# A change to a kernel

A Trainium2 kernel in Tile. Each change is traced through the code before it is run; then its result is given, and at the end why.

## The reference

~~~python
import math
import jax, jax.numpy as jnp
from jax import lax
import numpy as np
D_MODEL = 1024
BATCH = 1
SEQ = 2048
DEPTH = 1
GLA_HEADS = 4
GLA_DK = 64
GLA_DV = 128
GLA_QK_WIDTH = GLA_HEADS * GLA_DK
GLA_WIDTH = GLA_HEADS * GLA_DV
GATE_RANK = 16
GATE_NORMALIZER = 16.0
CHUNK = 64
CONV_WIDTH = D_MODEL // 2
CONV_GROUPS = 8
CONV_K = 3
MIX_WIDTH = GLA_WIDTH + CONV_WIDTH
D_FF = int(math.ceil(8 * D_MODEL / 3 / 256) * 256)
NORM_EPS = 1e-6
COL_Q = GLA_QK_WIDTH
COL_K = GLA_QK_WIDTH
COL_V = GLA_WIDTH
COL_G = GLA_WIDTH
COL_A = GATE_RANK
COL_CB = CONV_WIDTH
COL_CC = CONV_WIDTH
COL_CH = CONV_WIDTH
IN_COLS = COL_Q + COL_K + COL_V + COL_G + COL_A + COL_CB + COL_CC + COL_CH
kernel_name = "hymba_gla_shortconv_block"
def rmsnorm(x, g):
    xf = x.astype(jnp.float32)
    y = xf * lax.rsqrt(jnp.mean(xf * xf, axis=-1, keepdims=True) + NORM_EPS)
    return (y * g.astype(jnp.float32)).astype(x.dtype)
def gla_chunked(q, k, v, log_a):
    bsz, seq, heads, dk = q.shape
    dv = v.shape[-1]
    n_chunks = seq // CHUNK
    def to_chunks(t):
        return t.astype(jnp.float32).reshape(bsz, n_chunks, CHUNK, heads, t.shape[-1]).transpose(1, 0, 3, 2, 4)
    q, k, v, log_a = to_chunks(q), to_chunks(k), to_chunks(v), to_chunks(log_a)
    b = jnp.cumsum(log_a, axis=-2)
    b_last = b[..., -1:, :]
    q_i = q * jnp.exp(b)
    k_i = k * jnp.exp(-b)
    k_s = k * jnp.exp(b_last - b)
    causal = jnp.tril(jnp.ones((CHUNK, CHUNK), dtype=bool))
    scores = jnp.einsum('nbhck,nbhsk->nbhcs', q_i, k_i)
    scores = jnp.where(causal, scores, 0.0)
    o_intra = jnp.einsum('nbhcs,nbhsv->nbhcv', scores, v)
    chunk_kv = jnp.einsum('nbhsk,nbhsv->nbhkv', k_s, v)
    chunk_decay = jnp.exp(b_last[..., 0, :])
    def step(state, inp):
        dec, kv_c = inp
        return dec[..., None] * state + kv_c, state
    state0 = jnp.zeros((bsz, heads, dk, dv), jnp.float32)
    _, state_prev = lax.scan(step, state0, (chunk_decay, chunk_kv))
    o_inter = jnp.einsum('nbhck,nbhkv->nbhcv', q_i, state_prev)
    o = o_intra + o_inter
    return o.transpose(1, 0, 3, 2, 4).reshape(bsz, seq, heads, dv)
def causal_depthwise_conv(u, w):
    seq = u.shape[1]
    u_pad = jnp.pad(u, ((0, 0), (CONV_K - 1, 0), (0, 0)))
    y = w[0] * u_pad[:, 0:seq]
    for j in range(1, CONV_K):
        y = y + w[j] * u_pad[:, j:j + seq]
    return y
def setup_inputs(seed: int = 0) -> dict:
    key = jax.random.key(seed)
    ks = jax.random.split(key, 16)
    f32 = jnp.float32
    n = lambda k, shape, scale: (jax.random.normal(k, shape, f32) * scale)
    return {
        "x": n(ks[0], (BATCH, SEQ, D_MODEL), 1.0),
        "norm1_g": 1.0 + n(ks[1], (DEPTH, D_MODEL), 0.02),
        "w_in": n(ks[2], (DEPTH, D_MODEL, IN_COLS), D_MODEL ** -0.5),
        "w_gate_up": n(ks[3], (DEPTH, GATE_RANK, GLA_QK_WIDTH), GATE_RANK ** -0.5),
        "b_gate": n(ks[4], (DEPTH, GLA_QK_WIDTH), 0.01),
        "gla_norm_g": 1.0 + n(ks[5], (DEPTH, GLA_DV), 0.02),
        "conv_w": n(ks[6], (DEPTH, CONV_K, CONV_WIDTH), CONV_K ** -0.5),
        "w_out": n(ks[7], (DEPTH, MIX_WIDTH, D_MODEL), MIX_WIDTH ** -0.5),
        "norm2_g": 1.0 + n(ks[8], (DEPTH, D_MODEL), 0.02),
        "w_ffn_gate": n(ks[9], (DEPTH, D_MODEL, D_FF), D_MODEL ** -0.5),
        "w_ffn_up": n(ks[10], (DEPTH, D_MODEL, D_FF), D_MODEL ** -0.5),
        "w_ffn_down": n(ks[11], (DEPTH, D_FF, D_MODEL), D_FF ** -0.5),
        "norm_f_g": 1.0 + n(ks[12], (D_MODEL,), 0.02),
    }
def reference(x, norm1_g, w_in, w_gate_up, b_gate, gla_norm_g, conv_w, w_out,
              norm2_g, w_ffn_gate, w_ffn_up, w_ffn_down, norm_f_g):
    bsz, seq, _ = x.shape
    splits = np.cumsum([COL_Q, COL_K, COL_V, COL_G, COL_A, COL_CB, COL_CC])
    for l in range(DEPTH):
        h = rmsnorm(x, norm1_g[l])
        proj = h @ w_in[l]
        p_q, p_k, p_v, p_g, p_a, c_b, c_c, c_h = jnp.split(proj, splits, axis=-1)
        q = p_q.reshape(bsz, seq, GLA_HEADS, GLA_DK) * (GLA_DK ** -0.5)
        k = p_k.reshape(bsz, seq, GLA_HEADS, GLA_DK)
        v = p_v.reshape(bsz, seq, GLA_HEADS, GLA_DV)
        gate_logits = (p_a @ w_gate_up[l] + b_gate[l]).astype(jnp.float32)
        log_a = (jax.nn.log_sigmoid(gate_logits) / GATE_NORMALIZER).reshape(bsz, seq, GLA_HEADS, GLA_DK)
        o = gla_chunked(q, k, v, log_a)
        o = rmsnorm(o, gla_norm_g[l]).astype(x.dtype)
        o = o * jax.nn.silu(p_g.reshape(bsz, seq, GLA_HEADS, GLA_DV))
        o_gla = o.reshape(bsz, seq, GLA_WIDTH)
        u = c_c * c_h
        o_conv = c_b * causal_depthwise_conv(u, conv_w[l])
        mixed = jnp.concatenate([o_gla, o_conv], axis=-1) @ w_out[l]
        x = x + mixed
        h2 = rmsnorm(x, norm2_g[l])
        ffn = (jax.nn.silu(h2 @ w_ffn_gate[l]) * (h2 @ w_ffn_up[l])) @ w_ffn_down[l]
        x = x + ffn
    return rmsnorm(x, norm_f_g)
_drawn_inputs = setup_inputs
def setup_inputs(seed=0):
    import zlib
    import numpy as np
    out = dict(_drawn_inputs(seed))
    spreads = {}
    factors = {'b_gate': 8.0, 'gla_norm_g': 6.834, 'norm2_g': 4.98, 'norm_f_g': 2.887}
    for name, (base, spread) in spreads.items():
        noise = np.random.default_rng([zlib.crc32(name.encode()), seed]).standard_normal(out[name].shape)
        drawn = base * np.exp(spread * noise) if base else spread * noise
        out[name] = __import__('jax').numpy.asarray(drawn.astype(out[name].dtype))
    for name, factor in factors.items():
        out[name] = (out[name] * factor).astype(out[name].dtype)
    return out
~~~

## The kernel

This version passes the check below. Parts that the changes do not touch are left out, as marked.

~~~python
from contextlib import ExitStack, contextmanager
from collections import deque
from itertools import chain
import concourse.bass as bass
import concourse.tile as tile
from concourse import mybir
from concourse._compat import with_exitstack
from concourse.masks import make_identity
F32 = mybir.dt.float32
F32R = mybir.dt.float32r
U32 = mybir.dt.uint32
I32 = mybir.dt.int32
AF = mybir.ActivationFunctionType
ALU = mybir.AluOpType
PSUM = bass.MemoryType.PSUM
DRAM = bass.MemoryType.DRAM
P = 128
D = 1024
SEQ = 2048
PB = 512
NB = SEQ // PB
KD = D // P
PT = PB // P
HEADS = 4
DFF = 2816
NF = DFF // P
GROUPS = (0, 2, 5, 8)
LAST_GROUP = GROUPS[-1]
EARLY = 7
EPS = 1e-6
PRODUCTS = [
# ... lines 32 to 34 left out
LATER = ("B21", "T3", "B22", "T4")
WHOLE = ("T3", "B22", "T4")
C_G1, C_G2, C_GF, C_BG, C_GN, C_CW = 0, 8, 16, 24, 26, 27
N_SMALL = 39
@with_exitstack
def tile_hymba_block(ctx, tc, x, xt, win, wa, wgu, wout, wffn, wdown, wdown_first, small, out):
    nc = tc.nc
    act, dve, pool, pe = nc.scalar, nc.vector, nc.gpsimd, nc.tensor
    def pool_of(name, bufs, **kw):
        return ctx.enter_context(tc.tile_pool(name=name, bufs=bufs, **kw))
    const = pool_of("const", 1)
    opp = pool_of("opp", 28)
    rawp = pool_of("rawp", 2)
    wqp = pool_of("wqp", 4)
    tp = pool_of("tp", 9)
    tiny = pool_of("tiny", 2)
    ps = pool_of("ps", 8, space=PSUM)
    dram = pool_of("dram", 1, space=DRAM)
    mixing = ExitStack()
    mixer = mixing.enter_context(tc.tile_pool(name="mixer", bufs=1))
    mtiny = mixing.enter_context(tc.tile_pool(name="mtiny", bufs=2))
    bx = [mixing.enter_context(tc.tile_pool(name="bx", bufs=11)), None]
    ident = const.tile([P, P], F32, name="ident")
    make_identity(nc, ident)
    ones = const.tile([P, P], F32, name="ones")
    dve.memset(ones[:], 1.0)
    mask = mixer.tile([P, 2, P], F32, name="mask")
    dve.memset(mask[:], 1.0)
    pool.affine_select(
        out=mask[:], in_=mask[:], compare_op=ALU.is_ge, fill=0.0, base=0,
        pattern=[[0, 2], [1, P]], channel_multiplier=-1,
    )
    one_t = ones[:, 0:1]
    eps = const.tile([P, 1], F32, name="eps")
    dve.memset(eps[:], EPS)
    sml = const.tile([P, N_SMALL], F32, name="sml")
    nc.sync.dma_start(sml[:], small)
    wgu_sb = mixer.tile([96, 256], F32R, name="wgu_sb")
    wa_sb = mixer.tile([P, 23 * 32], F32R, name="wa_sb")
    dve.memset(wa_sb[:].bitcast(F32), 0.0)
    scores = mixer.tile([P, HEADS, P], F32, name="scores")
    dve.memset(scores[:], 0.0)
    carry = mixer.tile([P, HEADS, P], F32, name="carry")
    state = [mixer.tile([P, P], F32, name=f"state{i}") for i in range(2)]
    halo = mixer.tile([P, 4, 2], F32, name="halo")
    dve.memset(halo[:], 0.0)
    def scratch(name, n):
        return [
            [dram.tile([P, PB], F32, name=f"{name}{b}_{i}") for i in range(n)] for b in range(NB)
        ]
    def made_ahead(name, n):
        return dram.tile([P, PB] if n in WHOLE else [P, 2, PB], F32, name=name)
    s_kq, s_d, s_v, s_g = scratch("sk", 4), scratch("sd", 2), scratch("sv", 4), scratch("sg", 4)
    s_x1 = scratch("sx", KD)
    s_mix = [[dram.tile([P, 2, PB], F32, name=f"sm{b}_{k}") for k in range(4)] for b in range(NB)]
    s_gla = [dram.tile([P, HEADS, 2, PB], F32, name=f"sgla{b}") for b in range(NB)]
    s_act = [
        [
            {
                n: made_ahead(f"sa{half}_{m}_{n}", n)
                for n in ("B11", "B12", "B21", "B22", "T1", "T2", "T3", "T4")
            }
            for m in range(NF // 2)
        ]
        for half in range(2)
    ]
    s_h2 = {n: [dram.tile([P, PB], F32, name=f"sf{n}_{k}") for k in range(4)] for n in LATER}
# ... lines 102 to 107 left out
    def col(c):
        return sml[:, c : c + 1]
    def bank(name="mm"):
        return ps.tile([P, PB], F32, name=name, tag="mm")
    def tt(name):
        return tp.tile([P, PB], F32, name=name, tag="t")
    def bt(name, shape=(P, PB)):
        return bx[0].tile(list(shape), F32, name=name, tag="b")
    def load(dst, src):
        return nc.sync.dma_start(dst, src)
    def store(dst, src):
        return nc.sync.dma_start(dst, src)
    last_hi, last_lo, raw_loads = [], [], []
    last_out = []
    second_weights, unit_splits, unsplit = [], [], []
    @contextmanager
    def behind(marks):
        with ExitStack() as stack:
            for m in marks:
                stack.enter_context(tc.issue_after(m.ins))
            yield
    def split(src, hi, lo):
        last_hi[:] = [act.activation(hi, src, AF.Copy)]
        last_lo[:] = [dve.tensor_tensor(lo, src, hi.bitcast(F32), ALU.subtract)]
        return last_lo[0]
    def rsqrt(y, v, l, y0):
        act.activation(l, v, AF.Ln)
        e = act.activation(y0, l, AF.Exp, scale=-0.5)
        newton(y, v, l, y0)
        return e
    def newton(y, v, l, y0):
        dve.tensor_tensor(l, y0, y0, ALU.mult)
        dve.scalar_tensor_tensor(l, l, -0.5, v, ALU.mult, ALU.mult)
        dve.scalar_tensor_tensor(y, l, 1.5, y0, ALU.add, ALU.mult)
    def column_rstd(ssq, n, rb=None):
        rb = ssq if rb is None else rb
        tot = bank("tot")
        pe.matmul(tot[:], ones[:], ssq[:], start=True, stop=True)
        finish_rstd(rb, tot, n)
        return rb
    def position_rstd(n, *sums, into=()):
        s, rb = bank("rs"), bank("rb_ps")
        tot, v, l = [s[:, i * PT : (i + 1) * PT] for i in range(3)]
        y = tiny.tile([P, PT], F32, name="py", tag="py")[:]
# ... lines 152 to 163 left out
        for dst in (rb, *into):
# ... lines 165 to 167 left out
    def rsqrt_by_exponent(v, l, y):
        li = l.bitcast(I32)
        dve.tensor_scalar(li, v.bitcast(I32), 1, None, ALU.arith_shift_right)
        dve.tensor_scalar(y.bitcast(I32), li, -1, 0x5F3759DF, ALU.mult, ALU.add)
        for _ in range(3):
            dve.tensor_tensor(l, v, y, ALU.mult)
            dve.scalar_tensor_tensor(l, l, -0.5, y, ALU.mult, ALU.mult)
            dve.scalar_tensor_tensor(y, l, 1.5, y, ALU.add, ALU.mult)
    last_rep = []
    def finish_rstd(v, tot, n, rb=None):
        l, y0 = bt("l"), bt("y0")
        act.activation(l[:], tot[:], AF.Ln, bias=eps[:], scale=1.0 / n)
        act.activation(y0[:], l[:], AF.Exp, scale=-0.5)
        dve.tensor_scalar(v[:], tot[:], 1.0 / n, EPS, ALU.mult, ALU.add)
        newton((v if rb is None else rb)[:], v[:], l[:], y0[:])
    background = []
    pace, ahead, hurry = [0], [], []
    def step():
        while background:
            try:
                next(background[0])
                return
            except StopIteration:
                background.pop(0)
    def tick():
        pace[0] += 1
        if pace[0] % 2 == 0 or hurry:
            step()
        elif ahead and pace[0] % 4 == 1:
            next(ahead[0], None)
    def in_turn(one, *others):
        for other in others:
            for _ in other:
                yield
                if next(one, True) is None:
                    yield
        yield from one
    def unhurried():
        hurry.clear()
        yield
    def pause(n):
        for _ in range(n):
            yield
    def drain_background(until=lambda: False):
        while background and not until():
            step()
    def split_op(src):
        o = opp.tile([P, 2, PB], F32R, name="op", tag="op")
        split(src, o[:, 0, :], o[:, 1, :])
        return o
    def no_operands():
        return {b: [] for _, b in PRODUCTS}
    def combine(src, g, rb, put):
        order = [kj for k in range(4) for kj in ((k, 0), (k, 1), (k + 4, 1), (k + 4, 0))]
        ahead = deque()
        def fetch():
            if order:
                k, j = order.pop(0)
                h = bt("h")
                load(h[:], src(k, j))
                ahead.append((k, j, h))
        def quad():
            k, j, h = ahead.popleft()
            fetch()
            return scaled(col(g + k), rb[j], h)
# ... lines 233 to 257 left out
    def build_first(quad, w):
        ops = {b: [] for _, b in PRODUCTS}
# ... lines 260 to 262 left out
        def weight(n, i, *marks):
            with ExitStack() as stack:
                for m in (last_exp[0], *marks):
                    stack.enter_context(tc.issue_after(m.ins))
                w[n] = weight_quarter(first_raw[0][:, i, :])
        weight("A11", 0, last_copy[0])
        los.append(last_lo[0])
        for j in range(2):
            for r in range(2):
                o[r, j] = bank()
            for k in range(KD):
# ... lines 274 to 277 left out
                x = opp.tile([P, 2, PB], F32R, name="op", tag="op")
# ... lines 279 to 296 left out
        def differences(wanted):
            for n, y, a, b in (
                ("T1", (0, 0), (0, 1), (0, 0)), ("T2", (0, 0), (4, 1), (0, 0)),
                ("T3", (0, 1), (4, 1), (0, 1)), ("T4", (0, 0), (4, 0), (0, 0)),
            ):
                for k in range(4 if n in wanted else 0):
                    yy, aa, bb = [h[k + dk, j] for dk, j in (y, a, b)]
                    with tc.issue_after(los[-1].ins):
                        dve.tensor_tensor(yy[:], aa[:], bb[:], ALU.subtract)
                    o = opp.tile([P, 2, PB], F32R, name="op", tag="op")
                    ops[n].append(o)
                    if n == "T4":
                        unsplit.append((yy, o))
                    else:
                        with behind(second_weights):
                            split(yy[:], o[:, 0, :], o[:, 1, :])
        return ops, [(r, j, o[r, j], True) for j in range(2) for r in range(2)], differences
    def plain_unit(src, ops, differences):
        raw = raw_weights(src)
        us, columns = [], (("B11", "B21"), ("B12", "B22"))
        w = [weight_quarter(raw[:, i, :]) for i in (0, 1, 3, 2)]
        second_weights[:] = last_hi + last_lo
        differences(("T1", "T2", "T3"))
        for r in range(2):
            for j in range(2):
                o = bank()
                for i, n in enumerate(columns[j]):
                    for k in range(4):
                        product_step(o, w[2 * r + i], ops[n], k, i == 0)
                    tick()
                us.append((r, j, settled(o, True), False))
        return us
    halves = []
    def weight_quarter(src):
        n = src.shape[-1]
        if halves:
            h = halves.pop()
        else:
            h = wqp.tile([P, 2, PB], F32R, name="wq", tag="wq")
            if n == PB // 2:
                halves.append(h[:, :, n:])
            h = h[:, :, 0:n]
        split(src, h[:, 0, :], h[:, 1, :])
        return h
    def raw_weights(src):
        n = src.shape[-1]
        raw = rawp.tile([P, 4 * PB], F32, name="raw", tag="raw")[:, 0 : 4 * n]
        raw = raw.rearrange("p (a n) -> p a n", a=4)
        raw_loads.append(load(raw, src))
        return raw
    def unit_weights(src, raw=None):
        raw = raw_weights(src) if raw is None else raw
        n = src.shape[-1]
        a11, a12, a22, a21 = [raw[:, i, :] for i in range(4)]
        s1 = rawp.tile([P, PB], F32, name="s1", tag="s1", bufs=1)[:, 0:n]
        w = {"A11": weight_quarter(a11)}
        pool.tensor_tensor(s1, a21, a22, ALU.add)
        pool.tensor_tensor(a21, a11, a21, ALU.subtract)
        pool.tensor_tensor(a11, s1, a11, ALU.subtract)
        w["S1"] = weight_quarter(s1)
        w["S2"] = weight_quarter(a11)
        w["A12"] = weight_quarter(a12)
        w["S3"] = weight_quarter(a21)
        pool.tensor_tensor(a12, a12, a11, ALU.subtract)
        w["S4"] = weight_quarter(a12)
        w["A22"] = weight_quarter(a22)
        halves.clear()
        return w
    def product_step(o, w, op, k, first):
        n = len(op)
        c = slice(k * P, (k + 1) * P)
        wh, wl = w[:, 0, c], w[:, 1, c]
        xh, xl = op[k][:, 0, :], op[k][:, 1, :]
        pe.matmul(o[:], wh, xh, start=first and k == 0, stop=False, skip_group_check=True)
        pe.matmul(o[:], wh, xl, start=False, stop=False, skip_group_check=True)
        return pe.matmul(o[:], wl, xh, start=False, stop=k == n - 1, skip_group_check=True)
    def unit(src, ops, into=None, onto=None, raw=None):
        w = unit_weights(src, raw)
        unit_splits[:] = last_hi + last_lo
        with behind(unit_splits):
            for y, o in unsplit:
                split(y[:], o[:, 0, :], o[:, 1, :])
        unsplit.clear()
        def mul(i, o=None):
            first = o is None
            o = bank() if first else o
            n, m = PRODUCTS[i]
            for k in range(len(ops[m])):
                product_step(o, w[n], ops[m], k, first)
            tick()
            return o
        def plus(t, o):
            dve.tensor_tensor(t[:], o[:], t[:], ALU.add)
            return t
        def copied(name, o, at):
            if onto is not None:
                return plus(onto[at], o)
            t = tt(name) if into is None else into[at]
            last_out[:] = [act.activation(t[:], o[:], AF.Copy)]
            return t
        oa = mul(0)
        c11 = copied("c11", oa, (0, 0))
        ob = mul(1)
        c22 = copied("c22", ob, (1, 1))
        mul(2, oa)
        c12 = copied("c12", oa, (0, 1))
        plus(c11, mul(3))
        mul(4, oa)
        plus(c22, oa)
        mul(5, ob)
        plus(c12, ob)
        mul(6, oa)
        if into is not None or onto is not None:
            copied("c21", oa, (1, 0))
        return [(0, 0, c11, False), (1, 1, c22, False), (0, 1, c12, False), (1, 0, oa, True)]
    def settled(c, in_psum):
        if not in_psum:
            return c
        s = tt("c11")
        act.activation(s[:], c[:], AF.Copy)
        return s
    last_silu = []
    def silu(c, in_psum):
        s = tt("sg") if in_psum else c
        last_silu[:] = [act.activation(s[:], c[:], AF.Silu)]
        return s
    def row_stats(b):
        ssq = mtiny.tile([P, PT, 2], F32, name="ssq", tag="ssq")
        def fetch(t):
            xs = [bt("xn") for _ in range(2)]
            for e, xn in enumerate(xs):
                r0 = b * PB + t * P
                load(xn[:], x[r0 : r0 + P, e * PB : (e + 1) * PB])
            return xs
# ... lines 431 to 442 left out
    def rows_rstd(ssq, tables=True):
        v, l, y0 = [mtiny.tile([P, PT], F32, name=n, tag=n) for n in ("msq", "rl", "ry")]
# ... lines 445 to 462 left out
    def row_squares(t):
        act.activation(rows[t], rows[t], AF.Square, accum_out=squares[1][:, t, 0:1])
    def first_loads():
        raw = rawp.tile([P, 4, PB], F32, name="raw", tag="raw")
        first_raw[:] = [raw]
        xrs = {}
        for b in range(2):
            squares[b] = mtiny.tile([P, PT, 2], F32, name="ssq", tag="ssq")
            for t in range(PT):
                xrs[b, t] = opp.tile([P, 2 * PB], F32, name="xr", tag="op")
# ... lines 473 to 484 left out
        q2 = opp.tile([P, 2, PB], F32, name="q", tag="op")
# ... lines 486 to 502 left out
        ssq = squares[0]
# ... lines 504 to 507 left out
    def scaled(g, rb, h, into=None):
        y = h if into is None else into
        last_scaled[:] = [dve.scalar_tensor_tensor(y[:], h[:], g, rb[:], ALU.mult, ALU.mult)]
        return y
    def gate_weights():
        raw = bt("wa", (P, KD, 32))
        load(raw[:], wa)
        top = wa_sb[:, 0 : 12 * 32].rearrange("p (k e c) -> p k e c", e=6, c=16)
        low = wa_sb[:, 12 * 32 : 20 * 32].rearrange("p (k e c) -> p k e c", e=4, c=16)
        r0, r1 = raw[:, 0:4, 0:16], raw[:, 4:8, 0:16]
        with behind(second_weights):
            split(r0, top[:, :, 2, :], top[:, :, 3, :])
            split(r0, top[:, :, 4, :], top[:, :, 5, :])
            split(r1, low[:, :, 2, :], low[:, :, 3, :])
        yield
    def build_h():
        def quad(k, j):
            in_psum = j == 0 and k >= 4
            return scaled(
                col(C_G1 + k), rbs["copy" if in_psum else j], raws[j, k],
                tt("h") if in_psum else None,
            )
        return build_first(quad, first_weights)
    def h1_ahead():
        def put(n, k, h):
            if n in WHOLE:
                store(s_h1[n][k][:], h[:])
                return
            hi, lo = [bx[0].tile([P, PB], F32R, name=e, tag="b") for e in ("hi", "lo")]
            split(h[:], hi[:], lo[:])
            for e, y in enumerate((hi, lo)):
                store(s_h1[n][k][:, e, :], y[:].bitcast(F32))
# ... lines 540 to 543 left out
    def load_pairs(src):
        ops = no_operands()
        for _, n in PRODUCTS:
            ops[n] = [(load_whole if n in WHOLE else load_pair)(p) for p in src[n]]
        return ops
    def load_whole(src):
        o = opp.tile([P, 2, PB], F32R, name="op", tag="op")
        load(o[:, 1, :].bitcast(F32), src[:])
        split(o[:, 1, :].bitcast(F32), o[:, 0, :], o[:, 1, :])
        return o
    def load_pair(src):
        o = opp.tile([P, 2, PB], F32R, name="op", tag="op")
        load(o[:].bitcast(F32), src[:])
        return o
    def second_factor():
        low = slice(64, 96)
        factor = carry.rearrange("p h c -> p (h c)")
        with tc.issue_after(last_hi[0].ins):
            act.activation(wgu_sb[:], factor[0:96, 0:256], AF.Copy)
        dve.tensor_tensor(
            wgu_sb[low, :], factor[low, 0:256], wgu_sb[low, :].bitcast(F32), ALU.subtract
        )
        dve.memset(carry[:], 0.0)
    def gate(half, ops):
        a = bank("a_ps")
        names = "B11", "T1", "B21", "B22"
        for n in names:
            for k in range(4):
                q = {"B11": 3 * k + 1, "T1": 3 * k, "B21": 2 * k + 13, "B22": 2 * k + 12}[n]
                w = wa_sb[:, 32 * q : 32 * q + P]
                for e in range(2):
                    pe.matmul(
                        a[:], w, ops[n][k][:, e, :], start=(n, k, e) == ("B11", 0, 0),
                        stop=n == "B22" and k == 3 and e == 1, skip_group_check=True,
                    )
        stacks = []
        if half == 0:
            second_factor()
        for j in range(2):
            stack = bx[0].tile([96, PB], F32R, name="a_sb", tag="b")
            r, low = [slice(32 * n, 32 * n + 32) for n in (j, 1 - j)]
            act.activation(stack[r, :], a[r, :], AF.Copy)
            act.activation(stack[64:96, :], a[r, :], AF.Copy)
            dve.tensor_tensor(stack[low, :], a[r, :], stack[r, :].bitcast(F32), ALU.subtract)
            stacks.append(stack)
        yield
        for j in range(2):
            small = decays[2 * half + j] = [
                mtiny.tile([P, 2, PT], F32, name=n, tag=n, bufs=4) for n in ("em", "dn", "el")
            ]
            for i in range(2):
                z = bank("z")
                pe.matmul(
                    z[:], wgu_sb[:, i * P : (i + 1) * P], stacks[j][:], start=True, stop=True
                )
                forget_gate(2 * half + j, i, z, *small)
                yield
# ... lines 601 to 618 left out
    def in_proj(half, ops, first=None, differences=None):
        def units():
            for u in range(12):
                with ExitStack() as stack:
                    if half == 0 and u == 1:
                        stack.enter_context(tc.issue_after(last_load[0].ins))
                    if half or u > 1:
                        us = unit(win[u], ops)
                    else:
                        us = plain_unit(win[u], ops, differences) if u else first
                if half == 0 and u == 1:
                    del ops["B12"]
                    differences(("T4",))
                yield us
        units = units()
        for dst, i0 in ((s_kq, 0), (s_kq, 2), (s_v, 0), (s_v, 2)):
            for r, j, c, p in next(units):
                store(dst[2 * half + j][i0 + r][:], settled(c, p)[:])
        for i0 in (0, 2):
            for r, j, c, p in next(units):
                store(s_g[2 * half + j][i0 + r][:], silu(c, p)[:])
        background.append(gla_half(half))
        for i0 in (0, 2):
            cc = {(r, j): settled(c, p) for r, j, c, p in next(units)}
            ch = {(r, j): c for r, j, c, _ in next(units)}
            for r in range(2):
                i = i0 + r
                left = halo[:, i, :]
                for j in range(2):
                    s = tp.tile([P, PB + 2], F32, name="u", tag="t")
                    dve.tensor_tensor(s[:, 2:], ch[r, j][:], cc[r, j][:], ALU.mult)
                    act.activation(s[:, 0:2], left, AF.Copy)
                    left = s[:, PB : PB + 2]
                    y = cc[r, j]
                    act.activation(y[:], s[:, 0:PB], AF.Copy, scale=col(C_CW + i))
                    for n in (1, 2):
                        dve.scalar_tensor_tensor(
                            y[:], s[:, n : n + PB], col(C_CW + 4 * n + i), y[:], ALU.mult, ALU.add
                        )
                if half == 0:
                    act.activation(halo[:, i, :], left, AF.Copy)
            for r, j, c, _ in next(units):
                y = cc[r, j]
                dve.tensor_tensor(y[:], c[:], y[:], ALU.mult)
                hi = tp.tile([P, PB], F32R, name="hi", tag="t")
                split(y[:], hi[:], y[:].bitcast(F32R))
                dst = s_mix[2 * half + j][i0 + r]
                store(dst[:, 0, :], hi[:].bitcast(F32))
                store(dst[:, 1, :], y[:])
    def gla_half(half):
        chunks = [(b, t) for b in (2 * half, 2 * half + 1) for t in range(PT)]
        with tc.issue_after(last_silu[0].ins):
            tables = act.preload_act_table_set("natural_log_exp_and_others")
        with tc.issue_after(tables.ins):
            nxt = gla_load(*chunks[0])
        o = None
        for n, (b, t) in enumerate(chunks):
            cur = nxt
            s = gla_scores(b, t, *cur)
            yield
            if o is not None:
                gla_finish(*chunks[n - 1], *o)
                yield
            if n + 1 < len(chunks):
                nxt = gla_load(*chunks[n + 1])
            o = gla_outputs(b, t, *s)
            yield
        gla_finish(b, t, *o)
        done.add((b, t))
        yield
    decays = {}
    done = set()
    def gla_load(b, t):
        s = slice(t * P, (t + 1) * P)
        kq, e, vt, g = [bt(n, (P, 4, P)) for n in ("kq", "ee", "vt", "gt")]
        for dst, src in ((kq, s_kq[b]), (e[:, 2:4, :], s_d[b]), (vt, s_v[b]), (g, s_g[b])):
            for i, r in enumerate(src):
                load(dst[:, i, :], r[:, s])
        act.activation(e[:, 0:2, :], e[:, 2:4, :], AF.Exp, scale=-1.0 / 16.0)
        act.activation(e[:, 2:4, :], e[:, 2:4, :], AF.Exp, scale=1.0 / 16.0)
# ... lines 699 to 703 left out
    def gla_scores(b, t, kq, kt, v, g):
        sc = [ps.tile([P, 2, P], F32, name="sc", tag="mm") for _ in range(2)]
# ... lines 706 to 712 left out
        kt_ps = ps.tile([P, 2, P], F32, name="kt_ps", tag="mm")
        for i in range(2):
            pe.transpose(kt_ps[:, i, :], kq[:, i, :], ident[:])
        v_ps = ps.tile([P, HEADS, P], F32, name="v_ps", tag="mm")
# ... lines 717 to 726 left out
    def gla_outputs(b, t, kq, kt, v, g):
        first = b == 0 and t == 0
        _, dn, el = decays[b]
        o = ps.tile([P, HEADS, P], F32, name="o_ps", tag="mm")
# ... lines 731 to 734 left out
        if b < NB - 1 or t < PT - 1:
            kv = ps.tile([P, 2, P], F32, name="kv", tag="mm")
            for i in range(2):
                for e in range(2):
                    pe.matmul(
                        kv[64 * e : 64 * e + 64, i, :], kt[:, i, 64 * e : 64 * e + 64],
                        v[:, 2 * i + e, :], start=True, stop=True,
                    )
            for i in range(2):
# ... lines 744 to 746 left out
                else:
                    kvs = mtiny.tile([P, P], F32, name="kvs", tag="kvs", bufs=1)
# ... lines 749 to 752 left out
        ssq, l, y0 = [mtiny.tile([P, HEADS], F32, name=n, tag=n) for n in ("hsq", "hl", "hy")]
        sq = mtiny.tile([P, P], F32, name="sq", tag="rep")
        for h in range(HEADS):
            act.activation(sq[:], o[:, h, :], AF.Square, accum_out=ssq[:, h : h + 1])
        dve.tensor_scalar(ssq[:], ssq[:], 1.0 / P, EPS, ALU.mult, ALU.add)
        rsqrt(ssq[:], ssq[:], l[:], y0[:])
        osb = bt("osb", (P, HEADS, P))
        rs = ssq[:].rearrange("p (h c) -> p h c", c=1).to_broadcast([P, HEADS, P])
        dve.tensor_tensor(osb[:], o[:], rs, ALU.mult)
        return osb, g
    def gla_finish(b, t, osb, g):
        ot = ps.tile([P, HEADS, P], F32, name="ot", tag="mm")
        for h in range(HEADS):
            pe.transpose(ot[:, h, :], osb[:, h, :], ident[:])
        dve.scalar_tensor_tensor(osb[:], ot[:], col(C_GN), g[:], ALU.mult, ALU.mult)
        split(osb[:], g[:].bitcast(F32R), osb[:].bitcast(F32R))
        for e, y in enumerate((g, osb)):
            store(s_gla[b][:, :, e, t * P : (t + 1) * P], y[:])
    def plain_weights(src, n):
        raw = rawp.tile([P, 4, PB], F32, name="raw", tag="raw")
        load(raw[:, 0:n, :], src)
        for i in range(n):
            h = weight_quarter(raw[:, i, :])
            for k in range(4):
                yield h[:, 0, k * P : (k + 1) * P], h[:, 1, k * P : (k + 1) * P]
    def sum_squares(ssq, y, first):
        if first:
            act.activation(ssq[:], y, AF.Square)
        else:
            q = tt("q")
            act.activation(q[:], y, AF.Square)
            pool.tensor_tensor(ssq[:], ssq[:], q[:], ALU.add)
    def build_mix(half):
        def pair(b, k):
            return load_pair(s_gla[b][:, k] if k < HEADS else s_mix[b][k - HEADS])
        return [[pair(2 * half + j, k) for j in range(2)] for k in range(KD)]
    def out_proj(half, ops, ahead=None, rest=None):
        ssq = []
        ws = chain.from_iterable(plain_weights(wout[u], 4) for u in range(4))
        for d0 in range(0, KD, 2):
            o = {(e, j): bank() for e in range(2) for j in range(2)}
            for k in range(KD):
                for e in range(2):
                    wh, wl = next(ws)
                    for j in range(2):
                        m = ops[k][j]
                        pe.matmul(o[e, j][:], wh, m[:, 0, :], start=k == 0, stop=False)
                        pe.matmul(o[e, j][:], wh, m[:, 1, :], start=False, stop=False)
                    for j in range(2):
                        pe.matmul(
                            o[e, j][:], wl, ops[k][j][:, 0, :], start=False, stop=k == KD - 1
                        )
                if k == 3:
                    ys = {}
                    for e in range(2):
                        for j in range(2):
                            ys[e, j] = tt("y")
                            load(ys[e, j][:], xt[2 * half + j, :, d0 + e, :])
                if half:
                    for _ in range(1 if d0 == KD - 2 else 2):
                        next(rest if d0 == KD - 2 else ahead, None)
                tick()
            if d0 == 0:
                ssq += [
                    tiny.tile([P, PB], F32, name=f"ssx{j}", tag=f"ssx{j}", bufs=1)
                    for j in range(2)
                ]
            for e in range(2):
                for j in range(2):
                    b, dt = 2 * half + j, d0 + e
                    y = ys[e, j]
                    dve.tensor_tensor(y[:], y[:], o[e, j][:], ALU.add)
                    store(s_x1[b][dt][:], y[:])
                    sum_squares(ssq[j], y[:], dt == 0)
        return ssq
    def h2_first(ssq, ops):
        for _ in range(6):
            yield
        rb = []
        for j in range(2):
            rb.append(tiny.tile([P, PB], F32, name="rb2", tag="rb"))
            column_rstd(ssq[j], D, rb[j])
            yield
        def put(n, k, h):
            if n in LATER:
                store(s_h2[n][k][:], h[:])
            else:
                ops[n].append(split_op(h[:]))
        yield from combine(lambda k, j: s_x1[j][k][:], C_G2, rb, put)
    def h2_rest(ops):
        hs = deque()
        order = [(n, k) for n in LATER[:-1] for k in range(4)]
        def fetch():
            if order:
                n, k = order.pop(0)
                h = bt("h")
                load(h[:], s_h2[n][k][:])
                hs.append((n, h))
        for _ in range(4):
            fetch()
        while hs:
            for _ in range(2):
                n, h = hs.popleft()
                ops[n].append(split_op(h[:]))
                fetch()
            yield
        for k in range(4):
            o = opp.tile([P, 2, PB], F32R, name="op", tag="op")
            whole = o[:, 1, :].bitcast(F32)
            load(whole, s_h2[LATER[-1]][k][:])
            ops[LATER[-1]].append(o)
            unsplit.append((whole, o))
    def h2_ahead(ssq):
        rb = []
        for j in range(2):
            for _ in range(2):
                yield
            rb.append(position_rstd(D, ssq[j]))
        def put(n, k, h):
            if n in WHOLE:
                store(s_h2p[n][k][:], h[:])
            else:
                store_split(s_h2p[n][k], h)
        yield from combine(lambda k, j: s_x1[2 + j][k][:], C_G2, rb, put)
    def load_h2():
        ops, loads = no_operands(), raw_loads[-2]
        for _, n in PRODUCTS:
            for k in range(4):
                with tc.issue_after(loads.ins):
                    o = (load_whole if n in WHOLE else load_pair)(s_h2p[n][k])
                ops[n].append(o)
        return ops
    def ffn_up(half, ops):
        for m in range(NF // 2):
# ... lines 887 to 899 left out
            background.insert(0, split_later(s_act[half][m], values))
    def split_later(dst, values):
        for n, y in values:
            if n in WHOLE:
                store(dst[n][:], y[:])
        for n, y in values:
            if n not in WHOLE:
                store_split(dst[n], y)
                yield
    def store_split(dst, y):
        o = bx[1].tile([P, 2, PB], F32R, name="so", tag="so")
        split(y[:], o[:, 0, :], o[:, 1, :])
        store(dst[:], o[:].bitcast(F32))
    def act_op(half, m, n):
        return (load_whole if n in WHOLE else load_pair)(s_act[half][m][n])
    def ffn_down(half):
        y, early = {}, {}
        def group_op(m, n):
            return early.pop((m, n)) if (m, n) in early else act_op(half, m, n)
        for u, m0 in enumerate(GROUPS):
# ... lines 920 to 930 left out
            if last and half:
                begun = set()
                ssq = [
                    tiny.tile([P, PB], F32, name=f"ssx{j}", tag=f"ssx{j}", bufs=1) for j in range(2)
                ]
            for d0 in range(0, KD, 2):
# ... lines 937 to 941 left out
                if u == 0:
                    for d in (d0, d0 + 1):
                        if d < KD - 1:
                            pair = opp.tile([P, 2, PB], F32, name="y", tag="op")
# ... lines 946 to 970 left out
    def finish_later(half):
        for j in range(2):
            ssq = tiny.tile([P, PB], F32, name="ssx0", tag="ssx0", bufs=1)
# ... lines 974 to 986 left out
    def last_unit(src, ops, b12, y, ssq):
        raw = raw_weights(src)
        w = [weight_quarter(raw[:, i, :]) for i in (0, 1, 3, 2)]
        columns = (ops["B11"], ops["B21"]), (b12, ops["B22"])
        def gain(d, j):
            return act.activation(y[d, j], y[d, j], AF.Copy, scale=col(C_GF + d))
        totals = [bank("rs") for _ in range(2)]
        def add_up(j, ssq, first):
            for t in range(PT):
                pe.matmul(
                    totals[j][:, t : t + 1], ssq[:, t * P : (t + 1) * P], one_t,
                    start=first and t == 0, stop=not first, skip_group_check=True,
                )
        def factors(j):
            v, y0 = [tiny.tile([P, PT], F32, name="py", tag="py") for _ in range(2)]
            l = totals[j][:, PT : 2 * PT]
            dve.tensor_scalar(v[:], totals[j][:, 0:PT], 1.0 / D, EPS, ALU.mult, ALU.add)
            rsqrt(v[:], v[:], l, y0[:])
            rep = bt("rep", (P, PT, P))
            c = v.rearrange("p (t c) -> p t c", c=1)
            last_rep[:] = [dve.tensor_copy(rep[:], c.to_broadcast([P, PT, P]))]
            return rep
        def spread(j, rep):
            rb = bank("rb_ps")
            for t in range(PT):
                turned = pe.transpose(rb[:, t * P : (t + 1) * P], rep[:, t, :], ident[:])
            act.activation(ssq[j][:], rb[:], AF.Copy)
            return rb, turned
        def scale(j, d, rb):
            eng, by = (dve, rb) if rb is not None else (pool, ssq[j])
            eng.tensor_tensor(y[d, j], y[d, j], by[:], ALU.mult)
            store(out[2 + j, :, d, :], y[d, j])
# ... lines 1019 to 1024 left out
        for j in range(2):
            for r in range(2):
# ... lines 1027 to 1048 left out
                if not r:
                    pool.tensor_tensor(ssq[j][:], ssq[j][:], q[j][:], ALU.add)
                if j and not r:
                    add_up(0, ssq[0], True)
                    add_up(0, q[0], False)
                    rep = factors(0)
        for d in (4, 7):
            with tc.issue_after(added.ins):
                scale(0, d, rb)
        add_up(1, q[1], False)
        rep = factors(1)
        rb1, _ = spread(1, rep)
        for d in range(KD):
            scale(1, d, None if d in (2, 5) else rb1)
    act.preload_act_table_set("natural_log_exp_and_others")
    first_loads()
    for i in range(6):
        load(carry[16 * i : 16 * i + 16, 0:2, :], wgu[0:16, :].rearrange("p (h c) -> p h c", c=P))
    ops, first, differences = build_h()
    hurry.append(True)
    background.extend(
        [
# ... lines 1071 to 1075 left out
    in_proj(0, ops, first, differences)
    drain_background(lambda: len(background) < 2)
    ops = load_pairs(s_h1)
    background.append(gate(1, ops))
    in_proj(1, ops)
    drain_background(lambda: (1, PT - 1) in done)
    ssq = out_proj(0, build_mix(0))
    drain_background(lambda: (3, PT - 1) in done)
    h2 = no_operands()
    ssq = out_proj(1, build_mix(1), h2_first(ssq, h2), h2_rest(h2))
    ahead.append(h2_ahead(ssq))
    mixing.close()
    bx[:] = [
        ctx.enter_context(tc.tile_pool(name=n, bufs=bufs, reuse_waits="tile"))
        for n, bufs in (("fx", 11), ("fo", 3))
    ]
    for half in range(2):
        ffn_up(half, load_h2() if half else h2)
        ffn_down(half)
    drain_background()
    for _ in ahead[0]:
        pass
_INS = ["x", "xt", "win", "wa", "wgu", "wout", "wffn", "wdown", "wdown_first", "small"]
_OUTS = [((NB, P, KD, PB), "float32")]
def _layout(i):
# ... lines 1101 to 1106 left out
    def tiles(m, c0):
        return m[:, c0 : c0 + P].reshape(-1, P, P)
    def unit(m, c0, c1):
        t0, t1 = tiles(m, c0), tiles(m, c1)
        quads = [t0[:4], t0[4:], t1[4:], t1[:4]]
        return np.stack(quads).transpose(2, 0, 1, 3).reshape(P, 4, PB)
    win = [unit(w, s, s + P) for s in (k, q, v, v + 256, g, g + 256)]
    for i0 in (0, 256):
        win += [unit(w, s + i0, s + i0 + P) for s in (cc, ch, cb)]
# ... lines 1116 to 1123 left out
    def stream(m, n, group):
        t = np.stack([tiles(m, d * P) for d in range(KD)])
        t = t.reshape(KD // group, group, -1, P, P).transpose(0, 2, 1, 3, 4).reshape(n, 16, P, P)
        return t.transpose(0, 2, 1, 3).reshape(n, P, 4, PB)
    wd = np.asarray(i["w_ffn_down"])[0]
    def down(m0, n):
        us = []
        for d0 in range(0, KD, 2):
            t0, t1 = [tiles(wd, (d0 + e) * P)[2 * m0 : 2 * (m0 + n)] for e in range(2)]
            us.append(np.stack([t0[0::2], t0[1::2], t1[1::2], t1[0::2]]))
        return np.stack(us).transpose(0, 3, 1, 2, 4).reshape(-1, P, 4, n * P)
# ... lines 1135 to 1156 left out
def kernel(**inputs):
# ... lines 1158 to 1165 left out
    for name in _INS:
        a = given[name]
        arrays[f"in_{name}_dram"] = a
        args.append(
            nc.dram_tensor(
# ... lines 1171 to 1173 left out
    for i, (shape, dtype) in enumerate(_OUTS):
        dt = _mybir.dt.from_np(_np.dtype(dtype))
        args.append(nc.dram_tensor(f"out_{i}_dram", shape, dt, kind="ExternalOutput").ap())
# ... lines 1177 to 1182 left out
~~~

## The check

Each version is built for the chip and then run in the instruction-level simulator with its race detector on. The run must end, and the outputs must be finite and agree with the reference within bounds. A version can fail by a data race, a semaphore race, a deadlock, NaN or inf, wrong values, a read of memory that it has not written, or a refusal by the build. The simulator fills memory that was never written with NaN and refuses most reads of bytes that still belong to an earlier tile. Tile gives a tile its slot at its first write; tiles of one tag take their slots in the order in which the code first writes them, while other ready work may be reordered; a deadlock over slots is found when the kernel is built.

## Change 1, to the kernel above

~~~diff
--- before.py
+++ after.py
@@ -86,8 +86,9 @@
         return dram.tile([P, PB] if n in WHOLE else [P, 2, PB], F32, name=name)
     s_kq, s_d, s_v, s_g = scratch("sk", 4), scratch("sd", 2), scratch("sv", 4), scratch("sg", 4)
     s_x1 = scratch("sx", KD)
-    s_mix = [[dram.tile([P, 2, PB], F32, name=f"sm{b}_{k}") for k in range(4)] for b in range(NB)]
-    s_gla = [dram.tile([P, HEADS, 2, PB], F32, name=f"sgla{b}") for b in range(NB)]
+    s_mix = scratch("sm", 4)
+    s_gla = [dram.tile([P, HEADS, PB], F32, name=f"sgla{b}") for b in range(NB)]
+    s_mix4 = [dram.tile([P, PB], F32, name=f"smt{k}") for k in range(4)]
     s_act = [
         [
             {
@@ -328,7 +329,7 @@
         return us
     halves = []
     def weight_quarter(src):
-        n = src.shape[-1]
+        n = src.shape[-1] if len(src.shape) == 2 else PB
         if halves:
             h = halves.pop()
         else:
@@ -336,7 +337,10 @@
             if n == PB // 2:
                 halves.append(h[:, :, n:])
             h = h[:, :, 0:n]
-        split(src, h[:, 0, :], h[:, 1, :])
+        hi, lo = h[:, 0, :], h[:, 1, :]
+        if len(src.shape) == 3:
+            hi, lo = [y.rearrange("p (k c) -> p k c", c=P) for y in (hi, lo)]
+        split(src, hi, lo)
         return h
     def raw_weights(src):
         n = src.shape[-1]
@@ -345,10 +349,14 @@
         raw_loads.append(load(raw, src))
         return raw
     def unit_weights(src, raw=None):
-        raw = raw_weights(src) if raw is None else raw
-        n = src.shape[-1]
-        a11, a12, a22, a21 = [raw[:, i, :] for i in range(4)]
-        s1 = rawp.tile([P, PB], F32, name="s1", tag="s1", bufs=1)[:, 0:n]
+        s1 = rawp.tile([P, PB], F32, name="s1", tag="s1", bufs=1)
+        if src is None:
+            a11, a12, a22, a21 = raw
+            s1 = s1.rearrange("p (k c) -> p k c", c=P)
+        else:
+            raw = raw_weights(src) if raw is None else raw
+            a11, a12, a22, a21 = [raw[:, i, :] for i in range(4)]
+            s1 = s1[:, 0 : src.shape[-1]]
         w = {"A11": weight_quarter(a11)}
         pool.tensor_tensor(s1, a21, a22, ALU.add)
         pool.tensor_tensor(a21, a11, a21, ALU.subtract)
@@ -362,11 +370,13 @@
         w["A22"] = weight_quarter(a22)
         halves.clear()
         return w
+    def parts(o):
+        return o if isinstance(o, tuple) else (o[:, 0, :], o[:, 1, :])
     def product_step(o, w, op, k, first):
         n = len(op)
         c = slice(k * P, (k + 1) * P)
         wh, wl = w[:, 0, c], w[:, 1, c]
-        xh, xl = op[k][:, 0, :], op[k][:, 1, :]
+        xh, xl = parts(op[k])
         pe.matmul(o[:], wh, xh, start=first and k == 0, stop=False, skip_group_check=True)
         pe.matmul(o[:], wh, xl, start=False, stop=False, skip_group_check=True)
         return pe.matmul(o[:], wl, xh, start=False, stop=k == n - 1, skip_group_check=True)
@@ -660,11 +670,7 @@
             for r, j, c, _ in next(units):
                 y = cc[r, j]
                 dve.tensor_tensor(y[:], c[:], y[:], ALU.mult)
-                hi = tp.tile([P, PB], F32R, name="hi", tag="t")
-                split(y[:], hi[:], y[:].bitcast(F32R))
-                dst = s_mix[2 * half + j][i0 + r]
-                store(dst[:, 0, :], hi[:].bitcast(F32))
-                store(dst[:, 1, :], y[:])
+                store(s_mix[2 * half + j][i0 + r][:], y[:])
     def gla_half(half):
         chunks = [(b, t) for b in (2 * half, 2 * half + 1) for t in range(PT)]
         with tc.issue_after(last_silu[0].ins):
@@ -765,9 +771,7 @@
         for h in range(HEADS):
             pe.transpose(ot[:, h, :], osb[:, h, :], ident[:])
         dve.scalar_tensor_tensor(osb[:], ot[:], col(C_GN), g[:], ALU.mult, ALU.mult)
-        split(osb[:], g[:].bitcast(F32R), osb[:].bitcast(F32R))
-        for e, y in enumerate((g, osb)):
-            store(s_gla[b][:, :, e, t * P : (t + 1) * P], y[:])
+        store(s_gla[b][:, :, t * P : (t + 1) * P], osb[:])
     def plain_weights(src, n):
         raw = rawp.tile([P, 4, PB], F32, name="raw", tag="raw")
         load(raw[:, 0:n, :], src)
@@ -782,26 +786,88 @@
             q = tt("q")
             act.activation(q[:], y, AF.Square)
             pool.tensor_tensor(ssq[:], ssq[:], q[:], ALU.add)
+    def mixed(b, k):
+        return s_gla[b][:, k, :] if k < HEADS else s_mix[b][k - HEADS][:]
     def build_mix(half):
-        def pair(b, k):
-            return load_pair(s_gla[b][:, k] if k < HEADS else s_mix[b][k - HEADS])
-        return [[pair(2 * half + j, k) for j in range(2)] for k in range(KD)]
-    def out_proj(half, ops, ahead=None, rest=None):
+        return [[load_whole(mixed(2 * half + j, k)) for j in range(2)] for k in range(KD)]
+    def build_mix_sevens():
+        def slot():
+            return opp.tile([P, 2, PB], F32R, name="op", tag="op")
+        def whole(o):
+            return o[:, 1, :].bitcast(F32)
+        plain, sevens, b, t = [], no_operands(), {}, {}
+        for k in range(KD):
+            row = []
+            for j in range(2):
+                n = "B" + str(1 + k // 4) + str(1 + j)
+                o = b[n, k % 4] = slot()
+                load(whole(o), mixed(j, k))
+                lo = o[:, 1, :]
+                if n != "B21":
+                    x = t[n, k % 4] = slot()
+                    lo = x[:, 0, :]
+                split(whole(o), o[:, 0, :], lo)
+                row.append((o[:, 0, :], lo))
+                if n != "B12":
+                    sevens[n].append(row[-1])
+            plain.append(row)
+        def divide(y, n, m, k):
+            x = b[m, k][:, 1, :], t[m, k][:, 1, :]
+            split(y[:], *x)
+            sevens[n].append(x)
+        def making():
+            for k in range(4):
+                b11, b12, b22 = [whole(b[n, k]) for n in ("B11", "B12", "B22")]
+                y, z, b21 = [tt(n) for n in ("ty", "tz", "b21")]
+                load(b21[:], mixed(0, k + 4))
+                pool.tensor_tensor(y[:], b12, b11, ALU.subtract)
+                pool.tensor_tensor(z[:], b22, b12, ALU.subtract)
+                yield
+                divide(y, "T1", "B11", k)
+                divide(z, "T3", "B12", k)
+                yield
+                pool.tensor_tensor(y[:], b22, y[:], ALU.subtract)
+                yield
+                divide(y, "T2", "B22", k)
+                pool.tensor_tensor(y[:], b21[:], y[:], ALU.subtract)
+                store(s_mix4[k][:], y[:])
+                yield
+        def fourth(k):
+            lo, hi = t["B12", k][:, 0, :], b["B12", k][:, 0, :]
+            load(lo.bitcast(F32), s_mix4[k][:])
+            split(lo.bitcast(F32), hi, lo)
+            sevens["T4"].append((hi, lo))
+        return plain, sevens, making(), fourth
+    def out_proj(half, ops, ahead=None, rest=None, sevens=None, fourth=None):
         ssq = []
-        ws = chain.from_iterable(plain_weights(wout[u], 4) for u in range(4))
+        ws = chain.from_iterable(plain_weights(wout[u], 4) for u in range(2 if sevens else 4))
         for d0 in range(0, KD, 2):
+            if sevens and d0 >= KD // 2:
+                onto = {}
+                for r, j in ((0, 0), (1, 1), (0, 1), (1, 0)):
+                    onto[r, j] = tt("y")
+                    load(onto[r, j][:], xt[2 * half + j, :, d0 + r, :])
+                raw = raw_weights(wout[d0 // 2]).rearrange("p a (b e c) -> p (a b) e c", e=2, c=P)
+                quads = [raw[:, 4 * h : 4 * h + 4, e, :] for e, h in ((0, 0), (0, 1), (1, 1), (1, 0))]
+                unit(None, sevens, onto=onto, raw=quads)
+                tick()
+                for r, j in ((0, 0), (1, 1), (0, 1), (1, 0)):
+                    y = onto[r, j]
+                    store(s_x1[2 * half + j][d0 + r][:], y[:])
+                    sum_squares(ssq[j], y[:], False)
+                continue
             o = {(e, j): bank() for e in range(2) for j in range(2)}
             for k in range(KD):
                 for e in range(2):
                     wh, wl = next(ws)
                     for j in range(2):
                         m = ops[k][j]
-                        pe.matmul(o[e, j][:], wh, m[:, 0, :], start=k == 0, stop=False)
-                        pe.matmul(o[e, j][:], wh, m[:, 1, :], start=False, stop=False)
+                        xh, xl = parts(m)
+                        pe.matmul(o[e, j][:], wh, xh, start=k == 0, stop=False)
+                        pe.matmul(o[e, j][:], wh, xl, start=False, stop=False)
                     for j in range(2):
-                        pe.matmul(
-                            o[e, j][:], wl, ops[k][j][:, 0, :], start=False, stop=k == KD - 1
-                        )
+                        xh, _ = parts(ops[k][j])
+                        pe.matmul(o[e, j][:], wl, xh, start=False, stop=k == KD - 1)
                 if k == 3:
                     ys = {}
                     for e in range(2):
@@ -811,6 +877,10 @@
                 if half:
                     for _ in range(1 if d0 == KD - 2 else 2):
                         next(rest if d0 == KD - 2 else ahead, None)
+                if sevens:
+                    next(ahead, None)
+                    if d0 == 2 and k >= 4:
+                        fourth(k - 4)
                 tick()
             if d0 == 0:
                 ssq += [
@@ -1079,7 +1149,8 @@
     background.append(gate(1, ops))
     in_proj(1, ops)
     drain_background(lambda: (1, PT - 1) in done)
-    ssq = out_proj(0, build_mix(0))
+    plain, sevens, making, fourth = build_mix_sevens()
+    ssq = out_proj(0, plain, making, sevens=sevens, fourth=fourth)
     drain_background(lambda: (3, PT - 1) in done)
     h2 = no_operands()
     ssq = out_proj(1, build_mix(1), h2_first(ssq, h2), h2_rest(h2))
~~~

### Trace

1. The diff in order.
 - `s_mix` becomes `scratch("sm", 4)`, `s_gla` drops its hi/lo axis, and `s_mix4` adds four DRAM tiles.
 - `weight_quarter` accepts a 3-D source.
 - `unit_weights` accepts `src is None` with four quads, and `s1` is viewed as [P,4,P].
 - `parts` and `product_step` accept tuples.
 - `in_proj` stores y whole; `gla_finish` stores osb whole.
 - `mixed`, `build_mix` and the new `build_mix_sevens` use 28 opp tiles, plus tp tiles.
 - `out_proj` gains a seven-product path for d0 = 4 and 6, with calls to `making` and `fourth`.
 - The main body calls the new builder for half 0.

2. DRAM shapes. `s_gla[b][:, :, t*P:(t+1)*P]` is [P,4,128], and so is `osb[:]`. `mixed(b,k)` gives `s_gla[b][:, k, :]`, [P,512], or `s_mix[b][k-4][:]`, [P,512]. Four t trips fill all 512 columns. `drain_background(lambda: (1, PT - 1) in done)` puts every block 0 and 1 store earlier in program order. The mix stores come from `in_proj`, also earlier. `load_whole` reads [P,PB] into `o[:, 1, :]`. No element stays unwritten.

3. Are the opp slots enough? k runs 0..7 and j 0..1, so b takes 16. t takes one for each tile except the four of B21: 12. The sum is 28, exactly `pool_of("opp", 28)`. Every slot must therefore be freed by `in_proj(1)` and by `gate(1, ops)`. `in_proj(1)` makes 12 units of 7 ticks, 84 ticks, and at least every second one steps, so 42 steps. `gla_half(0)` takes about 25 steps. Its steps and the gate's few steps fit in 42, so the gate matmuls are issued before the builder. All old accessors precede the new first writes, and there is no cycle.

4. Operand contents. For B11, B12 and B22, `split(whole(o), o[:, 0, :], lo)` has lo in `t[:,0]`, so the whole value survives in `o[:,1]`. For B21 lo is in place, and `making` reloads it by `load(b21[:], mixed(0, k + 4))`, with j=0 and rows 4..7, which is B21. The name "B"+(1+k//4)+(1+j) gives B12 for k<4, j=1.

5. `making` by hand for k=0. Call 1: y = B12-B11, z = B22-B12. Call 2: T1 goes to `b[B11][:,1]`, `t[B11][:,1]`, whose whole value has no later reader; T3 goes to the B12 pair's row 1, last read in call 1. Call 3: y = B22-y = T2, the last read of B22. Call 4: T2 goes to B22's row 1; y = T2-B21 = T4 is stored. These match the passing `differences`, where T4 is the value held after T2 minus the h of row k+4, j 0. Row 0 of each pair, which the plain products read, is untouched. Tile tracks the overlaps, and Pool, ScalarE, VectorE and DMA touch only SBUF and DRAM here.

6. Does `making` finish in time? Four yields for each k makes 16 calls; out_proj offers 8 at d0=0 and 8 at d0=2. The store for k is in call 4(k+1): 4, 8, 12, 16. `fourth(0)` comes after call 13 and `fourth(3)` after call 16, at d0=2, k=7, since `next(ahead, None)` stands just before. The last is exactly on time, so `s_mix4[3]` is written before its load.

7. `fourth(k)` overwrites row 0 of both B12 tiles. Who still reads them? The plain step k'=0..3 with j=1 at d0=2 is the last; `fourth` is called from k'=4 on. d0=4 and 6 read only `sevens`. The T3 values are in row 1. Closed. `split(lo.bitcast(F32), hi, lo)` is the same in-place form as `load_whole`.

8. Does `sevens` have every list the products want? `n != "B12"` skips B12. If PRODUCTS held B12, its list would be empty, but `del ops["B12"]` in `in_proj` followed by `unit(win[u], ops)` rules it out. B11, B21, B22, T1, T2, T3 and T4 each end with four entries.

9. Weights. `stream` orders an output pair's 16 tiles as (k, e) when group is 2; the plain loop's k then e calls of `next(ws)` confirm that order. The view "p a (b e c) -> p (a b) e c" has a stride 512 and b stride 256 with count 2, so (a b) merges to stride 256, count 8 = k. Quads (e,h) = (0,0),(0,1),(1,1),(1,0) are a11, a12, a22, a21 as `unit` in the layout has them. Each is [P,4,128]; s1 and the hi/lo views have the same shape. `n = PB` pushes nothing on `halves`. The generator limited to `range(2)` yields 32 pairs, and two d0 trips take 16 each.

10. Result placement. `unit(..., onto=onto)` adds c11, c22, c12, c21 to `onto[r, j]`, loaded from `xt[2*half+j, :, d0+r, :]`. `copied("c21", oa, (1, 0))` runs because onto is given. Stores go to `s_x1[j][d0+r]`. `ssq` exists since d0=0, and False makes it accumulate. `unsplit` is empty at this time: the T4 entries went in the first `unit` of in_proj, and `h2_rest` runs later.

11. tp has nine slots of tag "t". At d0=0, k=3: ty, tz, b21 and four ys make seven. k=4 opens three more after making's first three have seen their last use in call 4. At d0=2, k=4: four ys plus three again. The q tiles come after making's use ends for the trip. d0=4: four onto tiles and one q at a time. No tile waits on an access that stands later in the code. The GLA steps run in ticks take bx and mtiny, not tp.

12. PSUM and wqp. The plain trips hold four banks; the unit holds oa, ob and one for `mul(3)`, fewer. Seven weight quarters through four wqp slots are consumed in the order of the products. Ticks number 16 + 2*8 = 32, the former number, so GLA progress does not slip. A new group starts with `start` on a fresh bank at k=0 only, as the has_written rule in the Trainium skill's PSUM page requires.

13. After the half: `build_mix(1)` takes 16 slots once sevens matmuls end, and h2_first adds B11, T1, T2 = 12, total 28. `parts` returns row views for those plain tiles. No tag grows in SBUF.

14. Weighing. No fault is found. The riskiest access is `fourth` reusing B12's row 0 and reading `s_mix4[3]`; `if d0 == 2 and k >= 4` after `next(ahead, None)` closes it. The exact 28 of 28 opp slots is the other narrow place, closed by all readers of the previous operands being issued first. The forecast is a pass.

Verdict before the run: it passes the check (chance of passing: 85 in 100).

### Result

The version passed the check. It also gave the right result on a Trainium2 chip.

## Why change 1 passed

A near version produced NaN or inf:

~~~text
NonfiniteError: smt3_222 has 65536 nan elements, 100%
~~~

From that version to this one:

~~~diff
--- before.py
+++ after.py
@@ -830,13 +830,12 @@
                 yield
                 divide(y, "T2", "B22", k)
-                pool.tensor_tensor(y[:], y[:], b21[:], ALU.subtract)
+                pool.tensor_tensor(y[:], b21[:], y[:], ALU.subtract)
                 store(s_mix4[k][:], y[:])
                 yield
-        def fourth():
-            for k in range(4):
-                lo, hi = t["B12", k][:, 0, :], b["B12", k][:, 0, :]
-                load(lo.bitcast(F32), s_mix4[k][:])
-                split(lo.bitcast(F32), hi, lo)
-                sevens["T4"].append((hi, lo))
+        def fourth(k):
+            lo, hi = t["B12", k][:, 0, :], b["B12", k][:, 0, :]
+            load(lo.bitcast(F32), s_mix4[k][:])
+            split(lo.bitcast(F32), hi, lo)
+            sevens["T4"].append((hi, lo))
         return plain, sevens, making(), fourth
     def out_proj(half, ops, ahead=None, rest=None, sevens=None, fourth=None):
@@ -881,6 +880,6 @@
                 if sevens:
                     next(ahead, None)
-                    if d0 == 2 and k == 4:
-                        fourth()
+                    if d0 == 2 and k >= 4:
+                        fourth(k - 4)
                 tick()
             if d0 == 0:
~~~

The fourth difference goes through DRAM, so each `s_mix4[k]` must be stored before it is loaded in code order. `making()` yields four times per k, and its store stands in calls 4, 8, 12 and 16. `out_proj` makes eight calls at `d0 == 0` and eight at `d0 == 2`. `fourth(k - 4)` follows `next(ahead, None)`, so `fourth(0)` comes after call 13 and `fourth(3)` after call 16, the call that stores tile 3.

The near version called `fourth()` once, at `d0 == 2 and k == 4`, after call 13. Tiles 0 to 2 had been stored by then. Tile 3 had not, and it was loaded full of NaN: the message names `smt3_222`, 65536 elements (128 x 512), 100%. The rule comes from the task's check: the simulator fills memory that was never written with NaN.

The same edit corrects the operand order. T4 must be B21 minus T2, as `differences` has it with `("T4", (0, 0), (4, 0), (0, 0))`. The near version's reversed sign would likely have given wrong values; that alone was not run.

Row 0 of the B12 tiles is free by then, since the plain products last read it at `d0 == 2`, k 0 to 3.

The trace in hindsight. The forecast was right. Step 6 decided it: stores in calls 4, 8, 12, 16, and `fourth(3)` after call 16, recounted and correct. Step 7 rightly closed the reuse of B12.

Step 5 is false where it says "y = T2-B21 = T4": the line is `pool.tensor_tensor(y[:], b21[:], y[:], ALU.subtract)`, so y = B21 - T2. Its account of `differences`, "the value held after T2 minus the h of row k+4, j 0", is reversed in the same way: the entry `("T4", (0, 0), (4, 0), (0, 0))` subtracts the held T2 from h of row k+4, j 0. The match is real only for B21 - T2, and the near version had the reversed order.

Step 12's "consumed in the order of the products" leans on the left-out `PRODUCTS`. Step 9's tile order does not need the left-out `wout` packing, since the printed plain loop with `next(ws)` fixes it. The pass supports both, and settles the exact 28 of 28 `opp` slots of step 3.

To carry over. When a generator stores scratch tiles piece by piece and another function loads them, count the generator's calls up to each load, the last piece included. Check operand order in each subtraction against the passing form.
